# A change to a kernel

A Trainium2 kernel in Tile. Each change is traced through the code before it is run; then its result is given, and at the end why.

## The inputs

From the reference program:

~~~python
D_MODEL = 1024
BATCH = 1
SEQ = 256
DEPTH = 4
HEAD_DIM = 64
ROT_DIM = HEAD_DIM // 4
ROPE_THETA = 500000.0
N_MIXERS = 3
A_HEADS = D_MODEL // HEAD_DIM
A_KV_HEADS = 4
A_WINDOW = 128
WIN_BLK = 128
B_HEADS = D_MODEL // HEAD_DIM
B_GROUPS = ((128, 1), (512, 4), (2048, 16))
C_HEADS = D_MODEL // HEAD_DIM
MOBA_BLOCK = 256
MOBA_TOPK = 3
MOBA_QCHUNK = 16
D_FF = ((8 * D_MODEL + 3 * 256 - 1) // (3 * 256)) * 256
DN_ALPHA = (2 * DEPTH) ** 0.25
DN_BETA = (8 * DEPTH) ** -0.25
LN_EPS = 1e-5
NEG = -1e30
kernel_name = "hybrid_swa_dilated_moba_deepnorm"
_drawn_inputs = setup_inputs
def setup_inputs(seed: int = 0) -> dict:
    key = jax.random.key(seed)
    ks = jax.random.split(key, 16)
    n_a = (DEPTH + 2) // 3
    n_b = (DEPTH + 1) // 3
    n_c = DEPTH // 3
    D = D_MODEL
    a_cols = (A_HEADS + 2 * A_KV_HEADS) * HEAD_DIM
    b_cols = len(B_GROUPS) * 3 * B_HEADS * HEAD_DIM
    c_cols = 3 * C_HEADS * HEAD_DIM
    nrm = lambda k, shape, fan_in, s=1.0: jax.random.normal(k, shape, jnp.float32) * (fan_in ** -0.5) * s
    return {
        "x": jax.random.normal(ks[0], (BATCH, SEQ, D), jnp.float32),
        "positions": jnp.broadcast_to(jnp.arange(SEQ, dtype=jnp.int32), (BATCH, SEQ)),
        "ln_g": 1.0 + 0.02 * jax.random.normal(ks[1], (DEPTH, 2, D), jnp.float32),
        "ln_b": 0.02 * jax.random.normal(ks[2], (DEPTH, 2, D), jnp.float32),
        "a_w_qkv": nrm(ks[3], (n_a, D, a_cols), D),
        "a_b_qkv": 0.02 * jax.random.normal(ks[4], (n_a, a_cols), jnp.float32),
        "a_sinks": 0.5 * jax.random.normal(ks[5], (n_a, A_HEADS), jnp.float32),
        "a_w_o": nrm(ks[6], (n_a, A_HEADS * HEAD_DIM, D), A_HEADS * HEAD_DIM, DN_BETA),
        "a_b_o": 0.02 * jax.random.normal(ks[7], (n_a, D), jnp.float32),
        "b_w_qkv": nrm(ks[8], (n_b, D, b_cols), D),
        "b_w_o": nrm(ks[9], (n_b, B_HEADS * HEAD_DIM, D), B_HEADS * HEAD_DIM, DN_BETA),
        "c_w_qkv": nrm(ks[10], (n_c, D, c_cols), D),
        "c_w_o": nrm(ks[11], (n_c, C_HEADS * HEAD_DIM, D), C_HEADS * HEAD_DIM, DN_BETA),
        "w_gate_up": nrm(ks[12], (DEPTH, D, 2 * D_FF), D),
        "w_down": nrm(ks[13], (DEPTH, D_FF, D), D_FF, DN_BETA),
    }
def setup_inputs(seed=0):
    import zlib
    import numpy as np
    out = dict(_drawn_inputs(seed))
    spreads = {}
    factors = {'a_b_qkv': 7.707, 'a_sinks': 8.0, 'a_b_o': 3.33}
    for name, (base, spread) in spreads.items():
        noise = np.random.default_rng([zlib.crc32(name.encode()), seed]).standard_normal(out[name].shape)
        drawn = base * np.exp(spread * noise) if base else spread * noise
        out[name] = __import__('jax').numpy.asarray(drawn.astype(out[name].dtype))
    for name, factor in factors.items():
        out[name] = (out[name] * factor).astype(out[name].dtype)
    return out
~~~

## The kernel

This version passes the check below.

~~~python
from contextlib import ExitStack
import numpy as np
import concourse.bass as bass
import concourse.tile as tile
from concourse import mybir
from concourse._compat import with_exitstack
from concourse.masks import make_identity
F32 = mybir.dt.float32
F16 = mybir.dt.float16
BF16 = mybir.dt.bfloat16
I32 = mybir.dt.int32
AF = mybir.ActivationFunctionType
OP = mybir.AluOpType
PSUM = bass.MemoryType.PSUM
P = 128
SEQ, D = 256, 1024
DEPTH = 4
NT = SEQ // P
NK = D // P
DH = 64
ROT = DH // 4
NF = 2816
NFB = NF // P
THETA = 500000.0
ALPHA = (2 * DEPTH) ** 0.25
EPS = 1e-5
NEG = -1e30
GROUPS = ((128, 1), (512, 4), (2048, 16))
WS = 256.0
QSC = DH ** -0.5
MAGIC = 12582912.0
TWO_PI = 6.283185307179586
C1, C2 = 6.28125, 0.0019350051879882812
C3 = TWO_PI - C1 - C2
@with_exitstack
def trunk(ctx, tc, a, out):
    nc = tc.nc
    pool = lambda name, bufs, **kw: ctx.enter_context(tc.tile_pool(name=name, bufs=bufs, **kw))
    const = pool("const", 1)
    raw_p = pool("raw", 3)
    w_p = pool("w", 4)
    big = pool("big", 1)
    two = pool("two", 2)
    sm = pool("sm", 4)
    acc = pool("acc", 4, space=PSUM)
    ats = pool("ats", 3, space=PSUM)
    pvp = pool("pvp", 1, space=PSUM)
    ident = const.tile([P, P], F32, name="ident")
    make_identity(nc, ident)
    masks = const.tile([P, 1920], BF16, name="masks")
    nhalf = const.tile([P, 1], F32, name="nhalf")
    nc.vector.memset(nhalf, -0.5)
    X = []
    for t in range(NT):
        xt = const.tile([P, D], F32, name=f"x{t}")
        nc.sync.dma_start(xt, a["x"][t * P:(t + 1) * P, :])
        X.append(xt)
    pos_i = const.tile([P, NT], I32, name="pos_i")
    nc.sync.dma_start(pos_i, a["positions"].rearrange("(t p) -> p t", p=P))
    inv = const.tile([P, ROT // 2], F32, name="inv")
    nc.sync.dma_start(inv, a["inv"].partition_broadcast(P))
    sinks = const.tile([P, 2, 16], F32, name="sinks")
    nc.sync.dma_start(sinks, a["a_sinks"].partition_broadcast(P))
    nc.sync.dma_start(masks, a["masks"])
    cc = const.tile([P, NT, ROT], F32, name="cc")
    ss = const.tile([P, NT, ROT], F32, name="ss")
    posf = const.tile([P, NT], F32, name="posf")
    nc.vector.tensor_copy(posf, pos_i)
    ang = const.tile([P, NT, ROT // 2], F32, name="ang")
    for t in range(NT):
        nc.vector.tensor_scalar(ang[:, t], inv, posf[:, t:t + 1], None, op0=OP.mult)
    trn = const.tile([P, NT, ROT // 2], F32, name="trn")
    nc.vector.tensor_scalar(trn, ang, 1.0 / TWO_PI, MAGIC, op0=OP.mult, op1=OP.add)
    nc.vector.tensor_scalar(trn, trn, MAGIC, None, op0=OP.subtract)
    for c in (C1, C2, C3):
        nc.vector.scalar_tensor_tensor(ang, trn, -c, ang, op0=OP.mult, op1=OP.add)
    nc.vector.tensor_scalar(ang, ang, 3.1415925, -3.1415925, op0=OP.min, op1=OP.max)
    sn = const.tile([P, 2, NT, ROT // 2], F32, name="sn")
    nc.scalar.activation(sn[:, 0], ang, AF.Sin)
    nc.scalar.activation(sn[:, 1], ang, AF.Sin, scale=0.5)
    h8 = ROT // 2
    nc.vector.tensor_copy(ss[:, :, h8:], sn[:, 0])
    nc.vector.tensor_scalar(ss[:, :, :h8], sn[:, 0], -1.0, None, op0=OP.mult)
    nc.vector.tensor_tensor(sn[:, 1], sn[:, 1], sn[:, 1], op=OP.mult)
    for j in range(2):
        nc.vector.tensor_scalar(cc[:, :, j * h8:(j + 1) * h8], sn[:, 1], -2.0, 1.0,
                                op0=OP.mult, op1=OP.add)
    ALL = slice(None)
    LAG, LF, LV = 4, 2, 3
    tok = lambda t: slice(t * P, (t + 1) * P)
    def load_w(src, n=8, piece=2048):
        hi = w_p.tile([P, 4096], F16, name="whi")
        lo = w_p.tile([P, 4096], F16, name="wlo")
        for c in range(0, n * 512, piece):
            m = min(piece, n * 512 - c)
            s = slice(c, c + m)
            r = raw_p.tile([P, 2048], F32, name="raw")
            nc.sync.dma_start(r[:, :m], src[:, s])
            nc.scalar.activation(hi[:, s], r[:, :m], AF.Copy, scale=WS)
            nc.vector.scalar_tensor_tensor(lo[:, s], r[:, :m], WS, hi[:, s],
                                           op0=OP.mult, op1=OP.subtract)
        return (hi.rearrange("p (k n) -> p k n", n=512), lo.rearrange("p (k n) -> p k n", n=512))
    def weight_list():
        for li in range(DEPTH):
            kind, j = li % 3, li // 3
            if kind == 0:
                for c in (2, 0, 1):
                    yield a["w_a"][j, c], 8
                wo_ = a["w_ao"][j]
            else:
                m, wo_ = (a["w_b"], a["w_bo"][0]) if kind == 1 else (a["w_c"], a["w_co"][0])
                for c in range(m.shape[0]):
                    yield m[c], 8
            for h in range(2):
                yield wo_[h], 8
            for c in range(NFB // 2):
                yield a["w_gu"][li, c], 8
            for h in range(2):
                for c, n in enumerate((8, 8, 6)):
                    yield a["w_dn"][li, h, :, 4096 * c:4096 * c + 512 * n], n
    weights = weight_list()
    loaded = []
    def prefetch(n=1):
        for _ in range(n):
            src = next(weights, None)
            if src is not None:
                loaded.append(load_w(*src))
    def next_w():
        prefetch()
        return loaded.pop(0)
    def mm3(ps, st, mv, start, stop):
        nc.tensor.matmul(ps, st[0], mv[0], start=start, stop=False)
        nc.tensor.matmul(ps, st[0], mv[1], start=False, stop=False)
        nc.tensor.matmul(ps, st[1], mv[0], start=False, stop=stop)
    def split(hi, lo, src, scale=None):
        nc.scalar.activation(hi, src, AF.Copy, scale=1.0 if scale is None else scale)
        if scale is None:
            nc.vector.tensor_tensor(lo, src, hi, op=OP.subtract)
        else:
            nc.vector.scalar_tensor_tensor(lo, src, scale, hi, op0=OP.mult, op1=OP.subtract)
    def sl2(pair, *idx):
        return tuple(p.__getitem__(idx) for p in pair)
    def weave(main, fill):
        nf = 0
        for i, step in enumerate(main):
            step()
            while nf < len(fill) and nf * len(main) < (i + 1) * len(fill):
                fill[nf]()
                nf += 1
        for step in fill[nf:]:
            step()
    def transpose_x(t, XT, half):
        ps = ats.tile([P, 4, P], F32, name="at")
        for j in range(4):
            k = 4 * half + j
            nc.tensor.transpose(ps[:, j], X[t][:, k * P:(k + 1) * P], ident)
        ks = slice(4 * half, 4 * half + 4)
        split(XT[0][:, ks, tok(t)], XT[1][:, ks, tok(t)], ps)
    def new_xt():
        return (big.tile([P, NK, SEQ], F16, name="xth"), big.tile([P, NK, SEQ], F16, name="xtl"))
    late, ready = [], set()
    def flush():
        while late:
            late.pop(0)()
    def proj(XT, w, t, evac):
        cell = {}
        def k_step(k):
            if k == 0:
                cell["ps"] = acc.tile([P, 512], F32, name="acc")
            mm3(cell["ps"], sl2(XT, ALL, k, tok(t)), sl2(w, ALL, k), k == 0, k == NK - 1)
            if k == LAG:
                flush()
            if k == NK - 1:
                evac(cell["ps"], t)
        return [lambda k=k: k_step(k) for k in range(NK)]
    def rope(y, t, nh):
        t1 = sm.tile([P, nh, ROT], F32, name="rope1", bufs=2)
        t2 = sm.tile([P, nh, ROT], F32, name="rope2", bufs=2)
        cb = cc[:, t:t + 1, :].to_broadcast([P, nh, ROT])
        sb0 = ss[:, t:t + 1, :h8].to_broadcast([P, nh, h8])
        sb1 = ss[:, t:t + 1, h8:].to_broadcast([P, nh, h8])
        e = nc.gpsimd
        e.tensor_tensor(t1, y[:, :, :ROT], cb, op=OP.mult)
        e.tensor_tensor(t2[:, :, :h8], y[:, :, h8:ROT], sb0, op=OP.mult)
        e.tensor_tensor(t2[:, :, h8:], y[:, :, :h8], sb1, op=OP.mult)
        e.tensor_tensor(y[:, :, :ROT], t1, t2, op=OP.add)
    def transpose_qk(y, t, dst):
        ps = ats.tile([P, 4, P], F32, name="at")
        for j in range(4):
            nc.tensor.transpose(ps[:, j], y[:, j * P:(j + 1) * P], ident)
        split(dst[0][:, :, tok(t)], dst[1][:, :, tok(t)], ps)
        ready.add((id(dst), t))
    pv = pvp.tile([P, 4, P], F32, name="pv")
    slot = [0]
    def attend(items, oT):
        st = {}
        def scores(i):
            t, pi, heads = items[i]
            nk, ng, nh = (t + 1) * P, len(heads[0][1]), len(heads)
            per, n = 512 // nk, nk * ng
            sk = heads[0][2]
            s = sm.tile([P, 768], F32, name="s", bufs=4)
            s = s[:, :nh * (n + (sk is not None))].rearrange("p (h n) -> p h n", h=nh)
            if sk is not None:
                nc.gpsimd.tensor_copy(s[:, :, n], sk)
            l = sm.tile([P, 4], F32, name="l", bufs=6)
            ps = None
            for hi, (hh, groups, _) in enumerate(heads):
                mn = sm.tile([P, 4], F32, name="mn", bufs=6)
                for g, (qT, kT, _, mk) in enumerate(groups):
                    u = hi * ng + g
                    if u % per == 0:
                        ps = ats.tile([P, 512], F32, name="at")
                    o = u % per * nk
                    mm3(ps[:, o:o + nk], sl2(qT, ALL, tok(t)), sl2(kT, ALL, slice(0, nk)), True, True)
                    init = mn[:, g - 1:g] if g else (3e38 if sk is None else sk[:, hi:hi + 1])
                    nc.vector.tensor_tensor_reduce(
                        s[:, hi, g * nk:(g + 1) * nk], ps[:, o:o + nk], mk[t], scale=-QSC, scalar=init,
                        op0=OP.add, op1=OP.min, accum_out=mn[:, g:g + 1])
                m = mn[:, ng - 1:ng]
                nc.scalar.activation(s[:, hi], s[:, hi], AF.Exp, bias=m, scale=-1.0, accum_out=l[:, hi:hi + 1])
            nc.vector.reciprocal(l[:, :nh], l[:, :nh])
            for hi in range(nh):
                nc.vector.tensor_scalar(s[:, hi, :n], s[:, hi, :n], l[:, hi:hi + 1], None, op0=OP.mult)
            st[i] = s
        def flip(i):
            t, pi, heads = items[i]
            nb = len(heads) * len(heads[0][1]) * (t + 1)
            s, parts = st[i], []
            nq = nb // len(heads)
            for b0 in range(0, nb, 4):
                bn = min(4, nb - b0)
                ps = ats.tile([P, 4, P], F32, name="at")
                for b in range(bn):
                    nc.tensor.transpose(ps[:, b], s[:, (b0 + b) // nq, tok((b0 + b) % nq)], ident)
                ph = sm.tile([P, 4, P], F16, name="ph")
                pl = sm.tile([P, 4, P], F16, name="pl")
                split(ph[:, :bn], pl[:, :bn], ps[:, :bn])
                parts += [(ph[:, b], pl[:, b]) for b in range(bn)]
            st[i] = parts
        def values(i):
            t, pi, heads = items[i]
            parts = st.pop(i)
            for hh, groups, _ in heads:
                o = pv[hh * DH:(hh + 1) * DH, slot[0]]
                nb = len(groups) * (t + 1)
                for b in range(nb):
                    g, kt = divmod(b, t + 1)
                    mm3(o, sl2(groups[g][2], ALL, kt), parts.pop(0), b == 0, b == nb - 1)
                if hh == 1:
                    split(oT[0][:, pi, tok(t)], oT[1][:, pi, tok(t)], pv[:, slot[0]])
                    slot[0] = (slot[0] + 1) % 4
        steps = []
        for i in range(len(items) + LV):
            for fn, lag in ((scores, 0), (flip, LF), (values, LV)):
                if 0 <= i - lag < len(items):
                    steps.append(lambda fn=fn, j=i - lag: fn(j))
        return steps
    def halves(tq, pr, hh):
        return sl2(tq, slice(hh * DH, (hh + 1) * DH), pr)
    def mask_tiles(off):
        return [masks[:, off:off + P], masks[:, off + P:off + 3 * P]]
    MA, MC = mask_tiles(0), mask_tiles(384)
    MB = [mask_tiles(768 + 384 * g) for g in range(3)]
    def layer_norm(idx, folded=False):
        gb = two.tile([P, 2, D], F32, name="gb", bufs=1)
        nc.sync.dma_start(gb[:, 0], a["ln_g"][idx].partition_broadcast(P))
        nc.sync.dma_start(gb[:, 1], a["ln_b"][idx].partition_broadcast(P))
        XT = new_xt()
        def one(t, PS):
            y = X[t]
            st = sm.tile([P, 2, 6], F32, name="st")
            for h in range(2):
                s = slice(512 * h, 512 * h + 512)
                nc.vector.scalar_tensor_tensor(y[:, s], X[t][:, s], 1.0 if folded else ALPHA * WS,
                                               PS[h, t], op0=OP.mult, op1=OP.add)
                nc.vector.bn_stats(st[:, h], y[:, s])
            mv = sm.tile([P, 4], F32, name="mv")
            nc.vector.bn_aggr(mv[:, 0:2], st.rearrange("p a b -> p (a b)"))
            nc.vector.tensor_scalar(mv[:, 2:3], mv[:, 1:2], EPS * WS * WS, None, op0=OP.add)
            nc.gpsimd.tensor_tensor(mv[:, 3:4], mv[:, 2:3], nhalf, op=OP.pow)
            for h in range(2):
                s = slice(512 * h, 512 * h + 512)
                nc.vector.scalar_tensor_tensor(y[:, s], y[:, s], mv[:, 0:1], gb[:, 0, s],
                                               op0=OP.subtract, op1=OP.mult)
                nc.vector.scalar_tensor_tensor(y[:, s], y[:, s], mv[:, 3:4], gb[:, 1, s],
                                               op0=OP.mult, op1=OP.add)
                if idx < 2 * DEPTH - 1:
                    transpose_x(t, XT, h)
                else:
                    nc.sync.dma_start(out[tok(t), s], y[:, s])
        return XT, one
    def new_ps():
        return {}
    def out_steps(PS, lhs, nk, w, h, t, ks, k0=0):
        def step(k):
            if (h, t) not in PS:
                PS[h, t] = acc.tile([P, 512], F32, name="acc")
            mm3(PS[h, t], sl2(lhs, ALL, k, tok(t)), sl2(w, ALL, k - k0), k == 0, k == nk - 1)
        return [lambda k=k: step(k) for k in ks]
    def run(steps):
        for f in steps:
            f()
    def ffn(li, XT):
        hT = tuple(big.tile([P, NFB, SEQ], F16, name=n) for n in ("hth", "htl"))
        def swiglu(ps, fs, ts):
            g, u = ps[:, :, 0], ps[:, :, 1]
            n = (ts.stop - ts.start)
            th = sm.tile([P, fs.stop - fs.start, n], F32, name="th", bufs=2)
            hf = sm.tile([P, fs.stop - fs.start, n], F32, name="hf", bufs=2)
            nc.scalar.activation(th, g, AF.Tanh, scale=0.5 / WS)
            nc.vector.scalar_tensor_tensor(th, th, 1.0, g, op0=OP.add, op1=OP.mult)
            nc.vector.scalar_tensor_tensor(hf, th, 0.5 / (WS * WS), u, op0=OP.mult, op1=OP.mult)
            split(hT[0][:, fs, ts], hT[1][:, fs, ts], hf)
        def block(w, c, js, ts):
            n = ts.stop - ts.start
            ps = acc.tile([P, len(js), 2, n], F32, name="acc")
            for ji, j in enumerate(js):
                for u in range(2):
                    cs = slice((2 * j + u) * P, (2 * j + u + 1) * P)
                    for k in range(NK):
                        mm3(ps[:, ji, u], sl2(w, ALL, k, cs), sl2(XT, ALL, k, ts), k == 0, k == NK - 1)
            swiglu(ps, slice(2 * c + js[0], 2 * c + js[-1] + 1), ts)
        early = [next_w(), next_w()]
        for t in range(NT):
            for c in range(2):
                block(early[c], c, (0, 1), tok(t))
        for c in range(2, NFB // 2):
            w = next_w()
            for j in range(2):
                block(w, c, (j,), slice(0, SEQ))
        PS = new_ps()
        for c in range(3):
            w = next_w()
            for k in range((8, 8, 6)[c]):
                for t in range(NT):
                    run(out_steps(PS, hT, NFB, w, 0, t, [8 * c + k], 8 * c))
        w = next_w()
        for k in range(8):
            for t in range(NT):
                run(out_steps(PS, hT, NFB, w, 1, t, [k]))
        ws = [next_w(), next_w()]
        XT, ln = layer_norm(2 * li + 1)
        for t in range(NT):
            run(out_steps(PS, hT, NFB, ws[0], 1, t, range(8, 16), 8))
            run(out_steps(PS, hT, NFB, ws[1], 1, t, range(16, 22), 16))
            ln(t, PS)
        return XT
    def hbuf(name):
        return big.tile([P, NFB, SEQ], F16, name=name).rearrange("p f s -> p (f s)").bitcast(F32)
    def finish(li, oT, items, kA, folded=False):
        w = [next_w(), next_w()]
        PS = new_ps()
        XT, ln = layer_norm(2 * li, folded)
        o = lambda t, ks: [f for k in ks for h in range(2) for f in out_steps(PS, oT, NK, w[h], h, t, [k])]
        i0 = [it for it in items if it[0] == 0]
        i1 = [it for it in items if it[0] == 1]
        f0 = o(0, range(kA))
        weave(attend(i0, oT), f0[:LAG] + [flush] + f0[LAG:])
        rest0 = o(0, range(kA, NK))
        weave(attend(i1, oT), rest0 + [lambda: ln(0, PS)] + o(1, range(kA)))
        run(o(1, range(kA, NK)))
        ln(1, PS)
        return XT
    def mixer_a(li, j, XT):
        bias = hbuf("hth")[:, :1536]
        nc.sync.dma_start(bias, a["a_b_qkv"][j].partition_broadcast(P))
        bo = hbuf("htl")[:, :D]
        nc.sync.dma_start(bo, a["a_b_o"][j].partition_broadcast(P))
        nsink = sm.tile([P, 16], F32, name="nsink", bufs=1)
        nc.vector.tensor_scalar(nsink, sinks[:, j], -1.0, None, op0=OP.mult)
        kT = (two.tile([P, 4, SEQ], F16, name="qkh1"), two.tile([P, 4, SEQ], F16, name="qkl1"))
        vv = (big.tile([P, NT, 4, DH], F16, name="avh"), big.tile([P, NT, 4, DH], F16, name="avl"))
        qTs = [(two.tile([P, 4, SEQ], F16, name="qkh0"), two.tile([P, 4, SEQ], F16, name="qkl0"))
               for _ in range(2)]
        def evac(c):
            def fn(ps, t):
                y = two.tile([P, 512], F32, name="qkv", bufs=3)
                nc.vector.scalar_tensor_tensor(y, ps, 1.0 / WS, bias[:, 512 * c:512 * c + 512],
                                               op0=OP.mult, op1=OP.add)
                yh = y.rearrange("p (h d) -> p h d", d=DH)
                if c < 2:
                    rope(yh, t, 8)
                    late.append(lambda: transpose_qk(y, t, qTs[c]))
                    return
                split(vv[0][:, t], vv[1][:, t], yh[:, 4:8])
                rope(yh[:, 0:4], t, 4)
                kd = two.tile([P, 512], F32, name="qkv", bufs=3)
                for r in range(2):
                    nc.scalar.activation(kd.rearrange("p (g r d) -> p g r d", g=4, r=2)[:, :, r], yh[:, 0:4],
                                         AF.Copy)
                late.append(lambda: transpose_qk(kd, t, kT))
            return fn
        def items(c):
            out = []
            for t in range(NT):
                for pr in range(4):
                    heads = []
                    for hh in range(2):
                        h = 8 * c + 2 * pr + hh
                        g = h // 4
                        heads.append((hh, [(halves(qTs[c], pr, hh), halves(kT, g, hh),
                                            sl2(vv, ALL, ALL, g), MA)],
                                      nsink[:, h - hh:h - hh + 2]))
                    out.append((t, 4 * c + pr, heads))
            return out
        oT = new_ot()
        wk, w0 = next_w(), next_w()
        for t in range(NT):
            run(proj(XT, wk, t, evac(2)))
            run(proj(XT, w0, t, evac(0)))
        w1 = next_w()
        weave(attend(items(0), oT), proj(XT, w1, 0, evac(1)) + proj(XT, w1, 1, evac(1)))
        nc.vector.tensor_scalar(bo, bo, WS, None, op0=OP.mult)
        for t in range(NT):
            nc.vector.scalar_tensor_tensor(X[t], X[t], ALPHA * WS, bo, op0=OP.mult, op1=OP.add)
        return finish(li, oT, items(1), 4, True)
    def new_ot():
        return (big.tile([P, NK, SEQ], F16, name="oth"), big.tile([P, NK, SEQ], F16, name="otl"))
    def mixer_bc(li, XT, ng, mks):
        oT = new_ot()
        vs, qks, vbufs = {}, {}, []
        vb = [big.tile([P, NFB, SEQ], F16, name=n)[:, :20].rearrange("p (b f) s -> p b (f s)", b=5)
              for n in ("hth", "htl")]
        def evac_qk(g, quad):
            qk = (two.tile([P, 4, SEQ], F16, name=f"qkh{g}"), two.tile([P, 4, SEQ], F16, name=f"qkl{g}"))
            qks[g, quad] = qk
            def fn(ps, t):
                y = two.tile([P, 512], F32, name="qkv", bufs=3)
                nc.scalar.activation(y, ps, AF.Copy, scale=1.0 / WS)
                rope(y.rearrange("p (h d) -> p h d", d=DH), t, 8)
                late.append(lambda: transpose_qk(y, t, qk))
            return fn
        def evac_v(slots):
            v = tuple(b[:, len(vbufs) % 5].rearrange("p (t h d) -> p t h d", t=NT, h=8) for b in vb)
            vbufs.append(v)
            for s, key in enumerate(slots):
                vs[key] = (v, 4 * s)
            def fn(ps, t):
                split(v[0][:, t].rearrange("p h d -> p (h d)"), v[1][:, t].rearrange("p h d -> p (h d)"),
                      ps, scale=1.0 / WS)
            return fn
        def chunks(quad):
            out = [evac_qk(g, quad) for g in range(ng)]
            if ng == 3:
                out.append(evac_v([(0, quad), (1, quad)]))
            if quad % 2 == 0:
                out.append(evac_v([(ng - 1, quad), (ng - 1, quad + 1)]))
            return out
        def qkv_steps(quad):
            steps = []
            for ev in chunks(quad):
                cell = []
                def step(i, ev=ev, cell=cell):
                    if i == 0:
                        cell.append(next_w())
                        cell.extend(proj(XT, cell[0], 0, ev) + proj(XT, cell[0], 1, ev))
                    cell[1 + i]()
                steps += [lambda i=i, s=step: s(i) for i in range(2 * NK)]
            return steps
        def items(quad):
            out = []
            for t in range(NT):
                for pr in range(2):
                    heads = []
                    for hh in range(2):
                        gl = []
                        for g in range(ng):
                            v, off = vs[g, quad]
                            qk = qks[g, quad]
                            gl.append((halves(qk, pr, hh), halves(qk, 2 + pr, hh),
                                       sl2(v, ALL, ALL, off + 2 * pr + hh), mks[g]))
                        heads.append((hh, gl, None))
                    for hs in ([heads] if ng == 1 else [heads[:1], heads[1:]]):
                        out.append((t, 2 * quad + pr, hs))
            return out
        first = chunks(0)
        w = [next_w(), next_w()]
        for t in range(NT):
            for c in range(2):
                run(proj(XT, w[c], t, first[c]))
        for ev in first[2:]:
            wc = next_w()
            for t in range(NT):
                run(proj(XT, wc, t, ev))
        if ng == 1:
            run(qkv_steps(1))
            weave(attend(items(0), oT), qkv_steps(2))
            weave(attend(items(1) + items(2), oT), qkv_steps(3))
        else:
            for quad in range(3):
                weave(attend(items(quad), oT), qkv_steps(quad + 1))
        return finish(li, oT, items(3), 6)
    XT = new_xt()
    for t in range(NT):
        for h in range(2):
            transpose_x(t, XT, h)
    for li in range(DEPTH):
        kind, j = li % 3, li // 3
        if kind == 0:
            XT = mixer_a(li, j, XT)
        elif kind == 1:
            XT = mixer_bc(li, XT, 3, MB)
        else:
            XT = mixer_bc(li, XT, 1, [MC])
        XT = ffn(li, XT)
def _chunks(w, cols):
    w = w[:, cols].reshape(NK, P, -1, 512)
    return np.ascontiguousarray(w.transpose(2, 1, 0, 3)).reshape(-1, P, 4096)
def _rows(w):
    k = w.shape[0] // P
    return np.ascontiguousarray(w.reshape(k, P, 2, 512).transpose(2, 1, 0, 3)).reshape(2, P, k * 512)
def _masks():
    i, j = np.arange(P)[:, None], np.arange(P)[None, :]
    def tiles(fn):
        one = np.where(fn(i - j), 0.0, NEG)
        prev = np.where(fn(i - j + P), 0.0, NEG)
        return [one, prev, one]
    ms = tiles(lambda d: (d >= 0) & (d <= 127)) + tiles(lambda d: d >= 0)
    for win, dil in GROUPS:
        ms += tiles(lambda d: (d >= 0) & (d <= win) & (d % dil == 0))
    import ml_dtypes
    return np.concatenate(ms, axis=1).astype(ml_dtypes.bfloat16)
def _lay(i):
    A = np.arange
    qkv = lambda t, quad, base=0: base + t * 1024 + quad * 256 + A(256)
    bcols = []
    for q in range(4):
        for g in range(3):
            bcols += [qkv(0, q, g * 3072), qkv(1, q, g * 3072)]
        bcols += [qkv(2, q, 0), qkv(2, q, 3072)]
        if q % 2 == 0:
            bcols += [qkv(2, q, 6144), qkv(2, q + 1, 6144)]
    ccols = []
    for q in range(4):
        ccols += [qkv(0, q), qkv(1, q)]
        if q % 2 == 0:
            ccols += [qkv(2, q), qkv(2, q + 1)]
    gu = []
    for f in range(NFB):
        gu += [f * P + A(P), NF + f * P + A(P)]
    cat = np.concatenate
    w = {
        "x": np.asarray(i["x"])[0],
        "positions": np.asarray(i["positions"])[0],
        "ln_g": np.asarray(i["ln_g"]).reshape(2 * DEPTH, D),
        "ln_b": np.asarray(i["ln_b"]).reshape(2 * DEPTH, D),
        "a_b_qkv": np.asarray(i["a_b_qkv"]), "a_sinks": np.asarray(i["a_sinks"]), "a_b_o": np.asarray(i["a_b_o"]),
        "w_a": np.stack([_chunks(np.asarray(m), A(1536)) for m in i["a_w_qkv"]]),
        "w_ao": np.stack([_rows(np.asarray(m)) for m in i["a_w_o"]]),
        "w_b": _chunks(np.asarray(i["b_w_qkv"])[0], cat(bcols)),
        "w_bo": np.stack([_rows(np.asarray(m)) for m in i["b_w_o"]]),
        "w_c": _chunks(np.asarray(i["c_w_qkv"])[0], cat(ccols)),
        "w_co": np.stack([_rows(np.asarray(m)) for m in i["c_w_o"]]),
        "w_gu": np.stack([_chunks(np.asarray(m), cat(gu)) for m in i["w_gate_up"]]),
        "w_dn": np.stack([_rows(np.asarray(m)) for m in i["w_down"]]),
        "masks": _masks(),
        "inv": (np.float32(THETA) ** (-np.arange(0, ROT, 2, dtype=np.float32) / np.float32(ROT))).astype(np.float32),
    }
    return {k: np.ascontiguousarray(v) for k, v in w.items()}
def kernel(**inputs):
    import concourse.bacc as _bacc
    from concourse.bass_utils import run_bass_kernel_spmd as _run
    nc = _bacc.Bacc("TRN2", target_bir_lowering=False, num_devices=1)
    arrays, aps = {}, {}
    for name, v in _lay(inputs).items():
        arrays[f"in_{name}"] = v
        aps[name] = nc.dram_tensor(f"in_{name}", v.shape, mybir.dt.from_np(v.dtype), kind="ExternalInput").ap()
    out = nc.dram_tensor("out_0", (SEQ, D), F32, kind="ExternalOutput").ap()
    with tile.TileContext(nc) as tc:
        trunk(tc, aps, out)
    r = _run(nc, [arrays], core_ids=[0])
    return r.results[0]["out_0"].reshape(1, SEQ, D)
~~~

## The check

Each version is built for the chip and then run in the instruction-level simulator with its race detector on. The run must end, and the outputs must be finite and agree with the reference within bounds. A version can fail by a data race, a semaphore race, a deadlock, NaN or inf, wrong values, a read of memory that it has not written, or a refusal by the build. The simulator fills memory that was never written with NaN and refuses most reads of bytes that still belong to an earlier tile. Tile gives a tile its slot at its first write; tiles of one tag take their slots in the order in which the code first writes them, while other ready work may be reordered; a deadlock over slots is found when the kernel is built.

## Change 1, to the kernel above

~~~diff
--- before.py
+++ after.py
@@ -86,7 +86,7 @@
         nc.vector.tensor_scalar(cc[:, :, j * h8:(j + 1) * h8], sn[:, 1], -2.0, 1.0,
                                 op0=OP.mult, op1=OP.add)
     ALL = slice(None)
-    LAG, LF, LV = 4, 2, 3
+    LAG, LF, LV, LO = 4, 2, 3, 4
     tok = lambda t: slice(t * P, (t + 1) * P)
     def load_w(src, n=8, piece=2048):
         hi = w_p.tile([P, 4096], F16, name="whi")
@@ -190,44 +190,51 @@
             nc.tensor.transpose(ps[:, j], y[:, j * P:(j + 1) * P], ident)
         split(dst[0][:, :, tok(t)], dst[1][:, :, tok(t)], ps)
         ready.add((id(dst), t))
-    pv = pvp.tile([P, 4, P], F32, name="pv")
-    slot = [0]
+    pv = pvp.tile([P, 2, 4, DH], F32, name="pv")
+    turn = [0]
     def attend(items, oT):
-        st = {}
+        st, quads = {}, {}
+        def quad(i):
+            t, heads = items[i]
+            return quads.setdefault((t, heads[0][0] // 4), {})
         def scores(i):
-            t, pi, heads = items[i]
+            t, heads = items[i]
             nk, ng, nh = (t + 1) * P, len(heads[0][1]), len(heads)
             per, n = 512 // nk, nk * ng
-            sk = heads[0][2]
+            sk, mk = heads[0][2], MASK[heads[0][3]][t]
+            q = quad(i)
+            if "l" not in q:
+                q["l"] = sm.tile([P, 4], F32, name="l", bufs=6)
             s = sm.tile([P, 768], F32, name="s", bufs=4)
             s = s[:, :nh * (n + (sk is not None))].rearrange("p (h n) -> p h n", h=nh)
             if sk is not None:
                 nc.gpsimd.tensor_copy(s[:, :, n], sk)
-            l = sm.tile([P, 4], F32, name="l", bufs=6)
+            mn = sm.tile([P, 4], F32, name="mn", bufs=6)
             ps = None
-            for hi, (hh, groups, _) in enumerate(heads):
-                mn = sm.tile([P, 4], F32, name="mn", bufs=6)
-                for g, (qT, kT, _, mk) in enumerate(groups):
+            for hi, (h, groups, _, _) in enumerate(heads):
+                m = None
+                for g, (qT, kT, _) in enumerate(groups):
                     u = hi * ng + g
                     if u % per == 0:
                         ps = ats.tile([P, 512], F32, name="at")
                     o = u % per * nk
                     mm3(ps[:, o:o + nk], sl2(qT, ALL, tok(t)), sl2(kT, ALL, slice(0, nk)), True, True)
-                    init = mn[:, g - 1:g] if g else (3e38 if sk is None else sk[:, hi:hi + 1])
-                    nc.vector.tensor_tensor_reduce(
-                        s[:, hi, g * nk:(g + 1) * nk], ps[:, o:o + nk], mk[t], scale=-QSC, scalar=init,
-                        op0=OP.add, op1=OP.min, accum_out=mn[:, g:g + 1])
-                m = mn[:, ng - 1:ng]
-                nc.scalar.activation(s[:, hi], s[:, hi], AF.Exp, bias=m, scale=-1.0, accum_out=l[:, hi:hi + 1])
-            nc.vector.reciprocal(l[:, :nh], l[:, :nh])
-            for hi in range(nh):
-                nc.vector.tensor_scalar(s[:, hi, :n], s[:, hi, :n], l[:, hi:hi + 1], None, op0=OP.mult)
+                    if u % per == per - 1 or g == ng - 1:
+                        g0 = max(0, g - u % per)
+                        c0, c1 = g0 * nk, (g + 1) * nk
+                        init = (3e38 if sk is None else sk[:, hi:hi + 1]) if m is None else m
+                        m = mn[:, 2 * hi + (g0 > 0):2 * hi + (g0 > 0) + 1]
+                        nc.vector.tensor_tensor_reduce(
+                            s[:, hi, c0:c1], ps[:, o + nk - (c1 - c0):o + nk], mk[:, c0:c1], scale=-QSC,
+                            scalar=init, op0=OP.add, op1=OP.min, accum_out=m)
+                nc.scalar.activation(s[:, hi], s[:, hi], AF.Exp, bias=m, scale=-1.0,
+                                     accum_out=q["l"][:, h % 4:h % 4 + 1])
             st[i] = s
         def flip(i):
-            t, pi, heads = items[i]
-            nb = len(heads) * len(heads[0][1]) * (t + 1)
+            t, heads = items[i]
+            nq = len(heads[0][1]) * (t + 1)
+            nb = len(heads) * nq
             s, parts = st[i], []
-            nq = nb // len(heads)
             for b0 in range(0, nb, 4):
                 bn = min(4, nb - b0)
                 ps = ats.tile([P, 4, P], F32, name="at")
@@ -239,29 +246,40 @@
                 parts += [(ph[:, b], pl[:, b]) for b in range(bn)]
             st[i] = parts
         def values(i):
-            t, pi, heads = items[i]
-            parts = st.pop(i)
-            for hh, groups, _ in heads:
-                o = pv[hh * DH:(hh + 1) * DH, slot[0]]
+            t, heads = items[i]
+            q, parts = quad(i), st.pop(i)
+            if "o" not in q:
+                q["o"] = pv[:, turn[0]]
+                turn[0] = 1 - turn[0]
+            for h, groups, _, _ in heads:
                 nb = len(groups) * (t + 1)
                 for b in range(nb):
                     g, kt = divmod(b, t + 1)
-                    mm3(o, sl2(groups[g][2], ALL, kt), parts.pop(0), b == 0, b == nb - 1)
-                if hh == 1:
-                    split(oT[0][:, pi, tok(t)], oT[1][:, pi, tok(t)], pv[:, slot[0]])
-                    slot[0] = (slot[0] + 1) % 4
+                    mm3(q["o"][:, h % 4], parts.pop(0), sl2(groups[g][2], ALL, kt), b == 0, b == nb - 1)
+            if h % 4 == 3:
+                nc.vector.reciprocal(q["l"], q["l"])
+                q["y"] = sm.tile([P, 4, DH], F32, name="oy", bufs=2)
+                nc.vector.tensor_tensor(q["y"], q["o"], q["l"].unsqueeze(2).to_broadcast([P, 4, DH]), op=OP.mult)
+        def collect(i):
+            t, heads = items[i]
+            h, q = heads[-1][0], quad(i)
+            if h % 4 != 3:
+                return
+            ps = ats.tile([P, 2, P], F32, name="at")
+            y = q["y"].rearrange("p h d -> p (h d)")
+            for j in range(2):
+                nc.tensor.transpose(ps[:, j], y[:, tok(j)], ident)
+            pr = slice(h // 4 * 2, h // 4 * 2 + 2)
+            split(oT[0][:, pr, tok(t)], oT[1][:, pr, tok(t)], ps)
         steps = []
-        for i in range(len(items) + LV):
-            for fn, lag in ((scores, 0), (flip, LF), (values, LV)):
+        for i in range(len(items) + LO):
+            for fn, lag in ((scores, 0), (flip, LF), (values, LV), (collect, LO)):
                 if 0 <= i - lag < len(items):
                     steps.append(lambda fn=fn, j=i - lag: fn(j))
         return steps
     def halves(tq, pr, hh):
         return sl2(tq, slice(hh * DH, (hh + 1) * DH), pr)
-    def mask_tiles(off):
-        return [masks[:, off:off + P], masks[:, off + P:off + 3 * P]]
-    MA, MC = mask_tiles(0), mask_tiles(384)
-    MB = [mask_tiles(768 + 384 * g) for g in range(3)]
+    MASK = [[masks[:, o:o + n * P], masks[:, o + n * P:o + 3 * n * P]] for o, n in ((0, 1), (384, 1), (768, 3))]
     def layer_norm(idx, folded=False):
         gb = two.tile([P, 2, D], F32, name="gb", bufs=1)
         nc.sync.dma_start(gb[:, 0], a["ln_g"][idx].partition_broadcast(P))
@@ -399,10 +417,9 @@
                     for hh in range(2):
                         h = 8 * c + 2 * pr + hh
                         g = h // 4
-                        heads.append((hh, [(halves(qTs[c], pr, hh), halves(kT, g, hh),
-                                            sl2(vv, ALL, ALL, g), MA)],
-                                      nsink[:, h - hh:h - hh + 2]))
-                    out.append((t, 4 * c + pr, heads))
+                        heads.append((h, [(halves(qTs[c], pr, hh), halves(kT, g, hh), sl2(vv, ALL, ALL, g))],
+                                      nsink[:, h - hh:h - hh + 2], 0))
+                    out.append((t, heads))
             return out
         oT = new_ot()
         wk, w0 = next_w(), next_w()
@@ -417,7 +434,7 @@
         return finish(li, oT, items(1), 4, True)
     def new_ot():
         return (big.tile([P, NK, SEQ], F16, name="oth"), big.tile([P, NK, SEQ], F16, name="otl"))
-    def mixer_bc(li, XT, ng, mks):
+    def mixer_bc(li, XT, ng):
         oT = new_ot()
         vs, qks, vbufs = {}, {}, []
         vb = [big.tile([P, NFB, SEQ], F16, name=n)[:, :20].rearrange("p (b f) s -> p b (f s)", b=5)
@@ -469,10 +486,10 @@
                             v, off = vs[g, quad]
                             qk = qks[g, quad]
                             gl.append((halves(qk, pr, hh), halves(qk, 2 + pr, hh),
-                                       sl2(v, ALL, ALL, off + 2 * pr + hh), mks[g]))
-                        heads.append((hh, gl, None))
+                                       sl2(v, ALL, ALL, off + 2 * pr + hh)))
+                        heads.append((4 * quad + 2 * pr + hh, gl, None, 1 if ng == 1 else 2))
                     for hs in ([heads] if ng == 1 else [heads[:1], heads[1:]]):
-                        out.append((t, 2 * quad + pr, hs))
+                        out.append((t, hs))
             return out
         first = chunks(0)
         w = [next_w(), next_w()]
@@ -500,9 +517,9 @@
         if kind == 0:
             XT = mixer_a(li, j, XT)
         elif kind == 1:
-            XT = mixer_bc(li, XT, 3, MB)
+            XT = mixer_bc(li, XT, 3)
         else:
-            XT = mixer_bc(li, XT, 1, [MC])
+            XT = mixer_bc(li, XT, 1)
         XT = ffn(li, XT)
 def _chunks(w, cols):
     w = w[:, cols].reshape(NK, P, -1, 512)
@@ -517,8 +534,8 @@
         prev = np.where(fn(i - j + P), 0.0, NEG)
         return [one, prev, one]
     ms = tiles(lambda d: (d >= 0) & (d <= 127)) + tiles(lambda d: d >= 0)
-    for win, dil in GROUPS:
-        ms += tiles(lambda d: (d >= 0) & (d <= win) & (d % dil == 0))
+    bm = [tiles(lambda d: (d >= 0) & (d <= win) & (d % dil == 0)) for win, dil in GROUPS]
+    ms += [m[0] for m in bm] + [x for m in bm for x in m[1:]]
     import ml_dtypes
     return np.concatenate(ms, axis=1).astype(ml_dtypes.bfloat16)
 def _lay(i):
~~~

### Trace

1. The hunks, in order.
- `LO = 4`: a new lag.
- `pv` becomes `[P, 2, 4, DH]` fp32 in `pvp`; `turn` replaces `slot`; `quad(i)` is keyed by `(t, h // 4)`.
- `scores`: one `l` per quad, one `mn` per item, one `tensor_tensor_reduce` per filled part of an `at` tile; normalisation is removed.
- `flip`: `nq` and `nb` are recomputed.
- `values`: the `mm3` operands are swapped, output goes to `q["o"][:, h % 4]`, and a new SBUF tag `oy` has bufs 2.
- `collect`: a new `at` tile, two transposes, `split` into `oT`.
- `MASK` replaces `MA`, `MC`, `MB`; items carry the global head and a mask index.
- `_masks` reorders the B masks.

2. Masks. `MASK[0]` is 0:128 and 128:384, and `MASK[1]` is 384:512 and 512:768, as before. `MASK[2]` is 768:1152 and 1152:1920. The host writes one0, one1, one2, then prev0, one0, prev1, one1, prev2, one2: 768 + 384 + 768 = 1920, the tile width. `tiles` calls each lambda at once, so `win, dil` are current. Layout and slices agree.

3. The fused reduce; does any slice miss its scores?
- B, t=0: nk=128, per=4, hi=0. It fires at g=2: g0=0, columns 0:384, o=256, `ps[:, 0:384]`, all written by three finished groups; m=`mn[:, 0:1]`.
- B, t=1: nk=256, per=2. At g=1: columns 0:512, `ps[:, 0:512]`, m=`mn[:, 0:1]`. At g=2: new `ps`, g0=2, columns 512:768, `ps[:, 0:256]`, init `mn[:, 0:1]`, m=`mn[:, 1:2]`; the mask part is prev2, one2.
- A and C, t=0: hi=1 gives u=1, o=128, g0=max(0,-1)=0, `ps[:, 128:256]`, m=`mn[:, 2:3]`. At t=1 it reads `ps[:, 256:512]`.
`m = None` resets per head, and init never aliases the accumulator output.

4. `q["l"]`. Is the full reciprocal reading unwritten columns? A and C write columns 0,1 in one item and 2,3 in the next; B writes one column in each of four items. `reciprocal` runs in `values` of the item whose last `h % 4 == 3`, three ticks after its `scores`. All four columns are written by then. The sink column is inside `s[:, hi]`, so `accum_out` still counts it. The minimum term gives exp(0)=1, so l ≥ 1 and the reciprocal is finite. `quads` is local to each `attend`; `items(1) + items(2)` gives four distinct keys.

5. `values`. The stationary operand is the transposed probabilities [128 keys, 128 queries], the moving one is `v[:, kt]` [128, 64], the output [128, 64] matches `q["o"][:, h % 4]`. `pv` is 2·4·64 = 512 fp32, one bank. The Trainium skill, "PSUM — Partial Sum Buffer", says a first matmul clears the written-bits, not the data, of the whole bank, so two open groups there would clash. Each head runs b=0..nb-1 without interruption inside one `values` call, so a later `start` finds only finished sums. All accesses name the one tile `pv`, so Tile orders the VectorE read of one half against the PE writes into the bank. The `tensor_tensor` has one PSUM input, as that page requires, and writes fp32 to SBUF. Whether `unsqueeze` exists on a tile is not decided by the printed lines.

6. Values. Unnormalised probabilities lie in [0,1], inside fp16; hi plus lo leaves an absolute error near 3e-8 per term, afterwards divided by l ≥ 1. Precision is no worse than with normalised terms.

7. `collect`. `y[:, tok(j)]` holds heads 4q+2j and 4q+2j+1; its transpose puts them on partitions 0:64 and 64:128 of `oT[:, 2q+j]`, the old `pi = h // 2` layout. For h=15, `pr` is 6:8. The loop runs to `len(items) + LO`, so the last `collect` is emitted inside its own `attend`. In `finish`, `f0` reads k < kA from earlier attends, `rest0` follows all of `attend(i0)`, and `o(1, range(kA, NK))` follows `attend(i1)`. Every `oT` block is written before its read.

8. The weave ratio changes; can a slot be wanted before its release? Step indices are s0=0, s1=1, s2=2, s3=4, s4=7, s5=11, s6=15.
- C, `items(0)` (16 steps) with 32 fills: quad 2 first writes `qkh0` at fill 12, after step 6. Quad 0's last reader is s3 at step 4.
- C, `items(1) + items(2)` (32 steps) with 16 fills: quad 3 writes at fill 12, after step 24; quad 1's readers ended at step 4. Quad 2 was flushed by its v chunk.
- `finish`: `flush` is a fill of the first weave and `weave` drains all fills, so the t=1 transposes precede `attend(i1)`.
- `oy` is written at tick i+3 and read at i+4; quads end at least two ticks apart, so two slots suffice. The new `at` tile is consumed by the `split` directly after it. `ph`/`pl` peak at four live tiles, B at t=1, with four slots.
No cycle appears.

9. SBUF, bytes per partition, tiles padded to 32.
- const: 512 + 3840 + 32 + 8192 + 32 + 32 + 128·3 + 32 + 64 + 64 + 128 = 13312.
- raw: 3·8192 = 24576. w: 8·8192 = 65536.
- big: 8192 + 22528 + 2048 + 8192 = 40960.
- two: 6·2·2048 + 8192 + 6144 = 38912.
- sm: rope 2048, s 12288, l 192, mn 192, ph/pl 8192, st 256, mv 128, th/hf 4096, nsink 64 = 27456; with `oy` 2048 it is 29504.
The total is 212800, up from 210752. The Trainium skill, "SBUF — State Buffer", gives about 208 KiB usable: 229376 − 16384 = 212992. The margin is under 200 bytes. Further reservations by the builder or `make_identity` are not in the printed lines. On the printed numbers the pools fit. PSUM stays at 4 + 3 + 1 = 8 banks.

10. Weighing. No certain fault was found in indices, ordering, accumulation or slots. The leading possible fault is a refusal for space, since `oy` leaves under 200 bytes against an approximate limit; the `unsqueeze` call is a smaller risk. The riskiest new access is the shared bank `pv`, closed by `b == 0, b == nb - 1` completing each group within one `values` call. The forecast is a pass.

Verdict before the run: it passes the check (chance of passing: 62 in 100).

### Result

The version read memory that it had not written, or went out of bounds.

~~~text
RuntimeError: Attempt to read data for sbuf tensor qkh0_164 (id: 29) accessed memory that's uninitialized
~~~

## Trying a fix

The message says that a read of `qkh0_164` touched bytes never written. This is likely `qTs[0]` of the first `mixer_a`. Its t=1 half is written by a `transpose_qk` still in `late` when `weave(attend(items(0), oT), ...)` starts; the first `flush` there is fill 4, at `k == LAG`. The `collect` steps, scheduled by `LO`, raise the main list from 24 steps to 32. With 16 fills, fill 4 needs 4·24 < 16(i+1), so it followed step 6; now 4·32 < 16(i+1) puts it after step 8. `scores(4)`, the first t=1 item, is step 7. A repair must flush before step 7. The other weaves flush before their t=1 readers, so only this fill list changes; `LAG` is shared and `collect` is wanted.

~~~diff
--- before.py
+++ after.py
@@ -428,5 +428,6 @@
             run(proj(XT, w0, t, evac(0)))
         w1 = next_w()
-        weave(attend(items(0), oT), proj(XT, w1, 0, evac(1)) + proj(XT, w1, 1, evac(1)))
+        f1 = proj(XT, w1, 0, evac(1)) + proj(XT, w1, 1, evac(1))
+        weave(attend(items(0), oT), f1[:3] + [flush] + f1[3:])
         nc.vector.tensor_scalar(bo, bo, WS, None, op0=OP.mult)
         for t in range(NT):
~~~

With 17 fills, the explicit `flush` is fill 3: 3·32 < 17(i+1) first holds at i=5, so the t=1 transposes precede `scores(4)` at step 7. The later flush inside the second projection still handles the new query tile's t=0 half. No tile is added; only one `at` use moves earlier. The failing build already reached the simulator, so space and `unsqueeze` are settled. Later layers and the values remain the risk, and they look sound. Chance of passing: 87 in 100.

The patched version passed the check.

The run confirms the cause and the early flush together; the patched version was not run on a chip. The patch cures the fault and keeps the whole change. The pending transpose now follows three projection steps instead of five. Its place still rests on the `weave` ratio, since `scores` does not itself wait for a pending `late` entry. The code shows no other weave to mend.

## Why change 1 failed

The rule is Tile's: it derives dependencies from traced order, so a read traced before its write has no writer to wait for. Here `weave` decides that order from the two lists it is given.

Before the change the deferred write came directly ahead of the first t=1 item, with no step to spare; only the ratio of the two list lengths protected these lines.

A chip would be harmed too (not run): heads 0 and 1 of tokens 128 to 255 would be scored from stale SBUF bytes.

The trace in hindsight. Step 8 raised the right matter, "The weave ratio changes", and listed s4=7 correctly. It asked "can a slot be wanted before its release?", worked through the two C weaves and `finish`, and placed the flush against its readers only for quad 2 and for `finish`. It never visited the weave in `mixer_a`, although the inequality it applied to fill 12 would have decided fill 4 there. `ready` is filled but never tested, so nothing in the code guards the order.

Step 10's "No certain fault was found in indices, ordering" is therefore false as to ordering, and with it the forecast of a pass. The total of 212800 in step 9 recounts correctly. The space and `unsqueeze` risks came to nothing: the build accepted both, and the patched version keeps `oy` and `unsqueeze`.

To carry over. When a change alters the number of steps in a list that is interleaved by ratio with another, recompute at every call site where each deferred write (here `flush()` of `late`) lands against its first reader, as well as where slots are released.
